# A change to a kernel

A Trainium2 kernel in Tile. Each change is traced through the code before it is run; then its result is given, and at the end why.

## The reference

~~~python
import jax, jax.numpy as jnp
from jax import lax
import numpy as np
D_MODEL = 2048
BATCH = 1
SEQ = 512
DEPTH = 1
CTX_LEN = 256
GRID_W = 64
N_HEADS = 8
N_KV_HEADS = 2
HEAD_DIM = 128
GROUP = N_HEADS // N_KV_HEADS
ATTN_WIDTH = N_HEADS * HEAD_DIM
KV_WIDTH = N_KV_HEADS * HEAD_DIM
CONV_WIDTH = D_MODEL - ATTN_WIDTH
CONV_GROUPS = 16
CONV_K = 3
IN_WIDTH = ATTN_WIDTH + 2 * KV_WIDTH + 3 * CONV_WIDTH
D_FF = 5632
ROPE_THETA = 10000.0
ROPE_AXIS_DIM = HEAD_DIM // 2
Q_BLOCK = 128
EPS = 1e-6
N_MOD = 6
kernel_name = "hybrid_gqa_shortconv_convffn_dit"
def rmsnorm(x, w):
    xf = x.astype(jnp.float32)
    y = xf * lax.rsqrt(jnp.mean(xf * xf, axis=-1, keepdims=True) + EPS)
    return (y * w.astype(jnp.float32)).astype(x.dtype)
def modulate(h, shift, scale):
    return h * (1.0 + scale[:, None, :]) + shift[:, None, :]
def dwconv3(x, w):
    xp = jnp.pad(x, ((0, 0), (1, 1), (0, 0)))
    return xp[:, :-2] * w[0] + xp[:, 1:-1] * w[1] + xp[:, 2:] * w[2]
def rope_axis(x, pos):
    half = ROPE_AXIS_DIM // 2
    freqs = ROPE_THETA ** (-jnp.arange(half, dtype=jnp.float32) / half)
    ang = pos.astype(jnp.float32)[:, None] * freqs[None, :]
    cos = jnp.cos(ang)[None, :, None, :]
    sin = jnp.sin(ang)[None, :, None, :]
    xf = x.astype(jnp.float32)
    x1, x2 = xf[..., :half], xf[..., half:]
    return jnp.concatenate([x1 * cos - x2 * sin, x2 * cos + x1 * sin], axis=-1)
def rope_2d(x, row, col):
    out = jnp.concatenate([rope_axis(x[..., :ROPE_AXIS_DIM], row),
                           rope_axis(x[..., ROPE_AXIS_DIM:], col)], axis=-1)
    return out.astype(x.dtype)
def split_proj(p):
    o = 0
    q = p[..., o:o + ATTN_WIDTH]; o += ATTN_WIDTH
    k = p[..., o:o + KV_WIDTH]; o += KV_WIDTH
    v = p[..., o:o + KV_WIDTH]; o += KV_WIDTH
    cb = p[..., o:o + CONV_WIDTH]; o += CONV_WIDTH
    cc = p[..., o:o + CONV_WIDTH]; o += CONV_WIDTH
    ch = p[..., o:o + CONV_WIDTH]
    return q, k, v, cb, cc, ch
def heads(t, n_heads):
    b, n = t.shape[:2]
    return t.reshape(b, n, n_heads, HEAD_DIM)
def attend(qb, k, v):
    b, nq = qb.shape[:2]
    qg = qb.reshape(b, nq, N_KV_HEADS, GROUP, HEAD_DIM)
    s = jnp.einsum('bqkgd,bskd->bkgqs', qg, k,
                   preferred_element_type=jnp.float32) * (HEAD_DIM ** -0.5)
    p = jax.nn.softmax(s, axis=-1).astype(v.dtype)
    o = jnp.einsum('bkgqs,bskd->bqkgd', p, v)
    return o.reshape(b, nq, ATTN_WIDTH)
def short_conv(cb, cc, ch, w):
    return cb * dwconv3(cc * ch, w)
def merge_groups(attn, conv, aon, con, w_o):
    return jnp.concatenate([rmsnorm(attn, aon), rmsnorm(conv, con)], axis=-1) @ w_o
def conv_ffn(h, w_up, w_conv, w_down):
    u = dwconv3(h @ w_up, w_conv)
    a, g = u[..., :D_FF], u[..., D_FF:]
    return (jax.nn.silu(g) * a) @ w_down
def setup_inputs(seed: int = 0) -> dict:
    key = jax.random.key(seed)
    ks = jax.random.split(key, 20)
    f32 = jnp.float32
    nrm = lambda k, s, sc: jax.random.normal(k, s, f32) * sc
    return {
        "x": nrm(ks[0], (BATCH, SEQ, D_MODEL), 1.0),
        "c": nrm(ks[1], (BATCH, D_MODEL), 1.0),
        "ctx": nrm(ks[2], (BATCH, CTX_LEN, D_MODEL), 1.0),
        "c_ctx": nrm(ks[3], (D_MODEL,), 1.0),
        "w_ada": nrm(ks[4], (DEPTH, D_MODEL, N_MOD * D_MODEL), 0.5 * D_MODEL ** -0.5),
        "b_ada": nrm(ks[5], (DEPTH, N_MOD * D_MODEL), 0.01),
        "norm1_w": 1.0 + nrm(ks[6], (DEPTH, D_MODEL), 0.02),
        "w_in": nrm(ks[7], (DEPTH, D_MODEL, IN_WIDTH), D_MODEL ** -0.5),
        "q_norm_w": 1.0 + nrm(ks[8], (DEPTH, HEAD_DIM), 0.02),
        "k_norm_w": 1.0 + nrm(ks[9], (DEPTH, HEAD_DIM), 0.02),
        "conv_w": nrm(ks[10], (DEPTH, CONV_K, CONV_WIDTH), CONV_K ** -0.5),
        "attn_out_norm_w": 1.0 + nrm(ks[11], (DEPTH, ATTN_WIDTH), 0.02),
        "conv_out_norm_w": 1.0 + nrm(ks[12], (DEPTH, CONV_WIDTH), 0.02),
        "w_o": nrm(ks[13], (DEPTH, D_MODEL, D_MODEL), D_MODEL ** -0.5),
        "norm2_w": 1.0 + nrm(ks[14], (DEPTH, D_MODEL), 0.02),
        "w_ffn_up": nrm(ks[15], (DEPTH, D_MODEL, 2 * D_FF), D_MODEL ** -0.5),
        "ffn_conv_w": nrm(ks[16], (DEPTH, CONV_K, 2 * D_FF), CONV_K ** -0.5),
        "w_ffn_down": nrm(ks[17], (DEPTH, D_FF, D_MODEL), D_FF ** -0.5),
        "final_norm_w": 1.0 + nrm(ks[18], (D_MODEL,), 0.02),
    }
def reference(x, c, ctx, c_ctx, w_ada, b_ada, norm1_w, w_in, q_norm_w, k_norm_w,
              conv_w, attn_out_norm_w, conv_out_norm_w, w_o, norm2_w,
              w_ffn_up, ffn_conv_w, w_ffn_down, final_norm_w):
    b, n, _ = x.shape
    rows = n // GRID_W
    row = jnp.repeat(jnp.arange(rows, dtype=jnp.int32), GRID_W)
    col = jnp.tile(jnp.arange(GRID_W, dtype=jnp.int32), rows)
    nb = n // Q_BLOCK
    xs, cs = x, ctx
    for i in range(DEPTH):
        last = i == DEPTH - 1
        mod = jax.nn.silu(c) @ w_ada[i] + b_ada[i]
        mod_c = jax.nn.silu(c_ctx)[None, :] @ w_ada[i] + b_ada[i]
        sh1, sc1, g1, sh2, sc2, g2 = jnp.split(mod, N_MOD, axis=-1)
        csh1, csc1, cg1, csh2, csc2, cg2 = jnp.split(mod_c, N_MOD, axis=-1)
        h = modulate(rmsnorm(xs, norm1_w[i]), sh1, sc1)
        hc = modulate(rmsnorm(cs, norm1_w[i]), csh1, csc1)
        q, k, v, cb, cc, ch = split_proj(h @ w_in[i])
        qc, kc, vc, cbc, ccc, chc = split_proj(hc @ w_in[i])
        q = rope_2d(rmsnorm(heads(q, N_HEADS), q_norm_w[i]), row, col)
        k = rope_2d(rmsnorm(heads(k, N_KV_HEADS), k_norm_w[i]), row, col)
        v = heads(v, N_KV_HEADS)
        kc = rmsnorm(heads(kc, N_KV_HEADS), k_norm_w[i])
        vc = heads(vc, N_KV_HEADS)
        k_all = jnp.concatenate([kc, k], axis=1)
        v_all = jnp.concatenate([vc, v], axis=1)
        q_blocks = q.reshape(b, nb, Q_BLOCK, N_HEADS, HEAD_DIM).swapaxes(0, 1)
        attn = lax.map(lambda qb: attend(qb, k_all, v_all), q_blocks)
        attn = attn.swapaxes(0, 1).reshape(b, n, ATTN_WIDTH)
        conv = short_conv(cb, cc, ch, conv_w[i])
        xs = xs + g1[:, None, :] * merge_groups(attn, conv, attn_out_norm_w[i],
                                                  conv_out_norm_w[i], w_o[i])
        if not last:
            qc = rmsnorm(heads(qc, N_HEADS), q_norm_w[i])
            attn_c = attend(qc, kc, vc)
            conv_c = short_conv(cbc, ccc, chc, conv_w[i])
            cs = cs + cg1[:, None, :] * merge_groups(attn_c, conv_c, attn_out_norm_w[i],
                                                       conv_out_norm_w[i], w_o[i])
        h2 = modulate(rmsnorm(xs, norm2_w[i]), sh2, sc2)
        xs = xs + g2[:, None, :] * conv_ffn(h2, w_ffn_up[i], ffn_conv_w[i], w_ffn_down[i])
        if not last:
            hc2 = modulate(rmsnorm(cs, norm2_w[i]), csh2, csc2)
            cs = cs + cg2[:, None, :] * conv_ffn(hc2, w_ffn_up[i], ffn_conv_w[i], w_ffn_down[i])
    return rmsnorm(xs, final_norm_w)
_drawn_inputs = setup_inputs
def setup_inputs(seed=0):
    import zlib
    import numpy as np
    out = dict(_drawn_inputs(seed))
    spreads = {}
    factors = {'b_ada': 3.565,
     'norm1_w': 7.475,
     'q_norm_w': 8.0,
     'k_norm_w': 8.0,
     'attn_out_norm_w': 8.0,
     'conv_out_norm_w': 8.0,
     'norm2_w': 8.0,
     'final_norm_w': 2.844}
    for name, (base, spread) in spreads.items():
        noise = np.random.default_rng([zlib.crc32(name.encode()), seed]).standard_normal(out[name].shape)
        drawn = base * np.exp(spread * noise) if base else spread * noise
        out[name] = __import__('jax').numpy.asarray(drawn.astype(out[name].dtype))
    for name, factor in factors.items():
        out[name] = (out[name] * factor).astype(out[name].dtype)
    return out
~~~

## The kernel

This version passes the check below. Parts that the changes do not touch are left out, as marked.

~~~python
import math
from contextlib import ExitStack
import numpy as np
import concourse.bass as bass
import concourse.tile as tile
from concourse import mybir
from concourse._compat import with_exitstack
F32 = mybir.dt.float32
F32R = mybir.dt.float32r
AF = mybir.ActivationFunctionType
ALU = mybir.AluOpType
MUL, ADD, SUB, POW = ALU.mult, ALU.add, ALU.subtract, ALU.pow
P = 128
D = 2048
KT = D // P
T = 512
NT = T // P
C = 256
S = T + C
H = 8
HKV = 2
GRID_W = 64
DFF = 5632
FT = DFF // P
CH = 4
EPS = 1e-6
# ... lines 27 to 41 left out
def tile_hybrid_block(ctx: ExitStack, tc: tile.TileContext, a: dict, out: bass.AP):
    nc = tc.nc
    pe, act, dve, pool, sp = nc.tensor, nc.scalar, nc.vector, nc.gpsimd, nc.sync
    PS = bass.MemoryType.PSUM
    cp = ctx.enter_context(tc.tile_pool(name="cp", bufs=1))
    sm = ctx.enter_context(tc.tile_pool(name="sm", bufs=4))
    wp = ctx.enter_context(tc.tile_pool(name="wp", bufs=3))
    hx = ctx.enter_context(tc.tile_pool(name="hx", bufs=40))
    tp = ctx.enter_context(tc.tile_pool(name="tp", bufs=7))
    dp = ctx.enter_context(tc.tile_pool(name="dp", bufs=1, space=bass.MemoryType.DRAM))
    def big(name):
        return hx.tile([P, T], F32, tag="hx", name=name)
# ... lines 54 to 62 stand in the diff
    ones = cp.tile([P, P], F32, name="ones")
    dve.memset(ones, 1.0)
    half = cp.tile([P, 8], F32, name="half")
    dve.memset(half, -0.5)
    sel = cp.tile([P, H, H], F32, name="sel")
    dve.memset(sel, 0.0)
    for h in range(H):
        dve.memset(sel[:, h, h:h + 1], 1.0)
    mod = cp.tile([P, 96], F32, name="mod")
    modc = cp.tile([P, 32], F32, name="modc")
    sil = cp.tile([P, D], F32, name="sil")
    rstd_c = cp.tile([P, T], F32, name="rstd_c")
    junk = cp.tile([P, 2 * T], F32, name="junk")
    accs = junk[:, T:]
    kraw = [junk[:, :T], cp.tile([P, T], F32, name="kraw1")]
    cacc, rcx = rstd_c[:, :C], rstd_c[:, C:]
    acca, rstd_a = kraw
# ... lines 80 to 85 stand in the diff
        wl = wp.tile([P, 1024], F32, tag="wl", name="wl")
        act.copy(r(wh[:, :n]), wr[:, :n])
# ... lines 88 to 100 stand in the diff
        return split_w(wr, n, eng)
    def mm3(ps, wh, wl, xh, xl, start, stop):
# ... lines 103 to 141 stand in the diff
        v = sm.tile([P, 16], F32, tag="rv", name="rv")[:, :n]
        dve.tensor_scalar(out=v, in0=src, scalar1=1.0 / width, scalar2=EPS, op0=MUL, op1=ADD)
        q = sm.tile([P, 16], F32, tag="rq", name="rq")[:, :n]
        for i in range(0, n, 8):
            e = min(i + 8, n)
            pool.tensor_tensor(out=q[:, i:e], in0=v[:, i:e], in1=half[:, :e - i], op=POW)
# ... lines 148 to 154 left out
    def spread(q, nt, psb):
        pe.matmul(psb, ones, diag(q, nt), start=True, stop=True)
    def rstd_sums(acc, nt, width, ps):
        for t in range(nt):
            pe.matmul(ps[:, 2 * t:2 * t + 2], acc[:, t * P:(t + 1) * P], ones[:, :2],
                      start=True, stop=True)
        return rstd_cols(ps[:, 0:2 * nt:2], nt, width)
    def rstd_spread(q, nt, ps, dst):
        spread(q, nt, ps[:, :nt * P])
        act.copy(dst, ps[:, :nt * P])
    def shift_split(t, bias, hi, lo):
        act.activation(r(hi), t, AF.Identity, bias=bias)
        dve.scalar_tensor_tensor(out=r(lo), in0=t, scalar=bias, in1=hi, op0=ADD, op1=SUB)
    def conv3(dst, src, w, w0, w1, w2):
        act.activation(dst, src, AF.Identity, scale=w1)
# ... lines 170 to 174 left out
    def add_square(acc, src, first, n=T, eng=None):
        if first:
            act.activation(acc, src, AF.Square)
        else:
            s = tmp("sq", n)
            act.activation(s, src, AF.Square)
            (eng or pool).tensor_tensor(out=acc, in0=acc, in1=s, op=ADD)
    arx = ctx.enter_context(ExitStack())
    arp = arx.enter_context(tc.tile_pool(name="arp", bufs=3, side="right"))
    def ar_tile():
        return arp.tile([P, 1024], F32, tag="ar", name="ar")
    def wr_tile():
        return wp.tile([P, 1024], F32, tag="wr", name="wr", bufs=4)
    psx = ctx.enter_context(ExitStack())
# ... lines 189 to 257 stand in the diff
            pool.tensor_tensor(out=qraw[i], in0=qraw[i], in1=rx, op=MUL)
# ... lines 259 to 270 stand in the diff
    ab = ctx.enter_context(ExitStack())
    kvp = ab.enter_context(tc.tile_pool(name="kvp", bufs=1, reuse_waits="tile"))
    cs = kvp.tile([P, T], F32, name="cs")
    sn = kvp.tile([P, T], F32, name="sn")
    Kh = [kvp.tile([P, S], F32, name=f"Kh{i}") for i in range(HKV)]
# ... lines 276 to 278 left out
    qs = kvp.tile([P, NT, H], F32, name="qs")
    qsn = kvp.tile([P, NT, H], F32, name="qsn")
    qb = kvp.tile([P, H], F32, name="qb")
    rest = list(range(32, 48)) + list(range(64, 80)) + list(range(48, 64))
    def ada2(n, tile_, eng=None):
# ... lines 284 to 290 stand in the diff
        for hf in range(2):
            wh, wl = load_w(a["w_in"][m, :, hf * 1024:(hf + 1) * 1024], 1024, eng)
            for kk in range(8):
                k = hf * 8 + kk
                sl = slice(kk * P, (kk + 1) * P)
                mm3(ps, wh[:, sl], wl[:, sl], hh[k], hl[k], k == 0, k == KT - 1)
                if parts and k in parts:
                    parts[k]()
        return ps
    def conv_mid(pc, ph):
        c = tmp("cc")
        act.copy(c, pc)
        dve.tensor_tensor(out=c, in0=c, in1=ph, op=MUL)
        return c
    def conv_out(g, c, pb):
# ... lines 306 to 312 stand in the diff
    with tc.tile_pool(name="scp", bufs=1, reuse_waits="tile") as scp:
        qacc = scp.tile([P, 2, H], F32, tag="qacc", name="qacc")
        shb, dgs = {}, {}
        def shift_diag(i):
            dgs[i] = [diag(mod[:, o:o + 4], 4) for o in (8 * i, 8 * i + 4)]
# ... lines 318 to 323 left out
        def shift_dot(i, h):
            wr = ar_tile()
            fetch(wr, a["w_qt"][h, :, 1024 * i:1024 * (i + 1)])
            dve.tensor_tensor_reduce(out=wr, in0=wr, in1=shb[i], op0=MUL, op1=ADD, scale=1.0,
                                     scalar=0.0, accum_out=qacc[:, i, h:h + 1])
        def ctx_stat(k):
            x = tmp("cx")
# ... lines 331 to 337 stand in the diff
            sp.dma_start(out=cs, in_=a["cos"])
            sp.dma_start(out=sn, in_=a["sin"])
            act.activation(cs, cs, AF.Identity, scale=w)
            act.activation(sn, sn, AF.Identity, scale=w)
        def rope(src, dst, eng):
            t2 = tmp("r2")
# ... lines 344 to 349 left out
        def head_sums(sqs, n):
# ... lines 351 to 354 left out
            rows = tmp("rows", n)
            act.copy(rows[:nh], ps[:nh, :n])
            return rows
        def head_cols(rows, nh, n):
            pt = psum("ht")
# ... lines 360 to 365 left out
        def mm3_half(ps, i, wh, wl, xh, xl, k):
            o = half_bank(ps, i)
            first, last = k == 0 and i == 0, k == KT - 1 and i == 1
# ... lines 369 to 390 left out
        def ctx_h(k2):
            x = tmp("cx")
            x2 = x.rearrange("p (a n) -> p a n", a=2)
            sp.dma_start(out=x2, in_=a["ctx"][:, 2 * k2:2 * k2 + 2])
            hi, lo = tmp("chi"), tmp("clo")
            for kk in range(2):
                k = k2 * 2 + kk
                dve.scalar_tensor_tensor(out=x2[:, kk], in0=x2[:, kk],
                                         scalar=modc[:, 16 + k:17 + k], in1=rcx, op0=MUL, op1=MUL)
                shift_split(x2[:, kk], modc[:, k:k + 1], half_bank(hi, kk), half_bank(lo, kk))
            hcs[k2] = (hi, lo) + load_w(a["w_kv"][k2], 1024)
        def ctx_kv(k2):
            if k2 == 0:
                v_["ck"], v_["cv"] = psum("ck"), psum("cv")
            pck, pcv = v_["ck"], v_["cv"]
            hi2, lo2, wh, wl = hcs.pop(k2)
            for kk in range(2):
                k = k2 * 2 + kk
                hi, lo = half_bank(hi2, kk), half_bank(lo2, kk)
                for i in range(HKV):
                    sl = slice(kk * 512 + i * P, kk * 512 + (i + 1) * P)
                    mm3_half(pck, i, wh[:, sl], wl[:, sl], hi, lo, k)
                sl = slice(kk * 512 + 256, kk * 512 + 512)
                for t in range(C // P):
                    ts = slice(t * P, (t + 1) * P)
                    mm3_half(pcv, t, hi[:, ts], lo[:, ts], wh[:, sl], wl[:, sl], k)
# ... lines 417 to 468 left out
        def q_b(h):
            if h == 0:
                v_["hr"] = psum("qr")
            pe.matmul(v_["hr"][:H, :], sel[:, h, :], qsq[h], start=h == 0, stop=h == H - 1)
        QE = (pool, dve)
        stats = [lambda k=k: ctx_stat(k) for k in range(KT // 2)]
        cq = []
        for k in range(KT):
            for j in (16 + k, k):
                if j not in joined:
# ... lines 479 to 488 stand in the diff
                        lst.pop(0)()
            ada2(min(na, 2), ar_tile)
            ada2(na - 2, ar_tile, pool)
        def q_bias():
            dve.tensor_tensor(out=qb[:, :NQ], in0=qacc[:, 0, :NQ], in1=qacc[:, 1, :NQ], op=ADD)
        acts = {}
        def at(s, f):
            acts.setdefault(s, []).append(f)
# ... lines 497 to 507 left out
        TIMES = (0,3,7,4,9)
# ... lines 509 to 511 left out
        at(1, lambda: shift_row(0))
        at(TIMES[1] - 1, lambda: shift_diag(1))
        at(TIMES[1], lambda: shift_row(1))
        at(TIMES[2], q_bias)
        at(1, k_a)
        at(2, k_b)
# ... lines 518 to 529 stand in the diff
            at(s, lambda h=h: q_b(h))
        kst = []
        for i in range(HKV):
            act.copy(kraw[i], g0[i])
            s = tmp("ksq")
            act.activation(s, g0[i], AF.Square)
# ... lines 536 to 538 left out
        ps, c = [], None
        for s in range(16):
            m = 7 if s == 0 else (20, 28, 12)[(s - 1) % 3] + 2 + (s - 1) // 3
            p_ = project(m, psum("pj"), eng=pool if s < 8 or s % 2 else None)
# ... lines 543 to 559 left out
    with tc.tile_pool(name="psS", bufs=2, space=PS, reuse_waits="tile") as psS, \
            tc.tile_pool(name="psB", bufs=1, space=PS, reuse_waits="tile") as psB, \
            tc.tile_pool(name="pp", bufs=4, reuse_waits="tile") as pp:
        def psum(name, bufs=1):
            return psB.tile([P, T], F32, tag=name, name=name, bufs=bufs)
        ah, al = [], []
        units = [(h, pr) for h in range(H) for pr in range(2)]
        qhl, probs, pts = {}, {}, {}
        def split_q(h):
            qh, ql = tmp("qh"), tmp("ql")
            act.copy(r(qh), qraw[h])
            pool.tensor_tensor(out=r(ql), in0=qraw[h], in1=qh, op=SUB)
            qhl[h] = (qh, ql)
        def scores(u):
# ... lines 574 to 577 left out
            for tt in range(2):
                t = pr * 2 + tt
                ts = slice(t * P, (t + 1) * P)
                sc = psS.tile([P, 2 * T], F32, tag="sc", name="sc")
                for o, n in ((0, T), (T, C)):
                    sl = slice(o, o + n)
                    pe.matmul(sc[:, sl], r(qh[:, ts]), r(Kh[kv][:, sl]), start=True, stop=False)
                    pe.matmul(sc[:, sl], r(qh[:, ts]), r(Kl[kv][:, sl]), start=False, stop=False)
                    pe.matmul(sc[:, sl], r(ql[:, ts]), r(Kh[kv][:, sl]), start=False, stop=True)
                st = sm.tile([P, 4], F32, tag="st4", name="st4", bufs=8)
                dve.reduce_max(out=st[:, 0:1], in_=sc[:, :S], axis=mybir.AxisListType.X)
                dve.tensor_tensor(out=st[:, 1:2], in0=st[:, 0:1], in1=qsn[:, t, h:h + 1], op=MUL)
                p_ = pp.tile([P, S], F32, tag="p", name="p")
# ... lines 591 to 600 stand in the diff
            pt = psum("pt", 2)
            for kk in range(2):
                for tt in range(2):
                    k = k2 * 2 + kk
                    pe.transpose(pt[:, kk * 256 + tt * P:kk * 256 + (tt + 1) * P],
                                 Pn[tt][:, k * P:(k + 1) * P], ident)
            ph, pl = big("ph"), big("pl")
            act.copy(r(ph), pt)
            dve.tensor_tensor(out=r(pl), in0=pt, in1=ph, op=SUB)
            pts[u, k2] = (ph, pl)
        po_ = {}
        def values(u, k2):
            h, pr = units[u]
            kv = h // (H // HKV)
            if k2 == 0:
                po_[u] = psum("po")[:, :256]
            po = po_[u]
            ph, pl = pts.pop((u, k2))
            for kk in range(2):
                k = k2 * 2 + kk
                vs = slice(kv * P, (kv + 1) * P)
                mm3(po, Vh[:, k, vs], Vl[:, k, vs], ph[:, kk * 256:(kk + 1) * 256],
                    pl[:, kk * 256:(kk + 1) * 256], k == 0, k == S // P - 1)
            if k2 < 2:
                return
            if pr == 0:
                ah.append(big("ah"))
# ... lines 628 to 652 stand in the diff
        for t in range(NT):
            pe.transpose(pt[:, t * H:(t + 1) * H], qrow[:H, t * P:(t + 1) * P], ident[:H, :H])
        for t in range(NT):
# ... lines 656 to 722 stand in the diff
    def psum(name):
        return psD.tile([P, T], F32, tag="ps", name=name)
# ... lines 725 to 738 stand in the diff
                                 op0=MUL, op1=MUL)
        dve.tensor_tensor(out=x, in0=ps, in1=x, op=ADD)
        add_square(accs, x, m == 0, eng=dve if m > 12 else pool)
        xs.append(x)
        ada2(1, wr_tile)
        if m < 4:
            hi = fp.tile([P, T], F32, tag="hid", name="fh")
            lo = fp.tile([P, T], F32, tag="hid", name="fl")
        else:
            hi, lo = big("hh"), big("hl")
        sc = mod[:, 64 + m:65 + m]
        act.activation(r(hi), x, AF.Identity, scale=sc)
# ... lines 751 to 756 stand in the diff
        conv3(ua, pa, T, col("ffn_conv_w", i), col("ffn_conv_w", 88 + i),
              col("ffn_conv_w", 176 + i))
        conv3(ug, pg, T, col("ffn_conv_w", 44 + i), col("ffn_conv_w", 132 + i),
              col("ffn_conv_w", 220 + i))
        act.activation(ug, ug, AF.Silu)
# ... lines 762 to 782 left out
    rows = {}
# ... lines 784 to 789 left out
    def bias_dot(i, n):
        wr = wr_tile()
# ... lines 792 to 796 left out
    st = None
    for k in range(KT):
        wh, wl = load_w(a["w_u0"][k], 6 * P, pool)
        for i in range(6):
            sl = slice(i * P, (i + 1) * P)
            mm3(g0[i], wh[:, sl], wl[:, sl], hh[k], hl[k], k == 0, k == KT - 1)
        if k == 0:
            st = psum("st")
# ... lines 805 to 817 left out
    hh, hl = [f[0] for f in fin], [f[1] for f in fin]
# ... lines 819 to 821 left out
        for p_ in (i, 3 + i):
# ... lines 823 to 828 left out
    def up(m):
        ps = psum("up")
        for hf in range(2):
            wh, wl = load_w(a["w_up"][m, :, hf * 1024:(hf + 1) * 1024], 1024)
            for kk in range(8):
                k = hf * 8 + kk
# ... lines 835 to 841 stand in the diff
            for mm in range(2):
                m = m2 * 2 + mm
                ps = psum("dn")[:, :n]
                for kk in range(CH):
                    sl = slice((mm * CH + kk) * P, (mm * CH + kk + 1) * P)
                    hi, lo = hid[c * CH + kk]
                    mm3(ps, wh[:, sl], wl[:, sl], hi[:, ts], lo[:, ts], kk == 0, kk == CH - 1)
# ... lines 849 to 856 stand in the diff
        pg = up(FT + i)
        hid.append(gate(i, pa, pg))
# ... lines 859 to 885 stand in the diff
def _layout(inputs):
    i = {k: np.asarray(v) for k, v in inputs.items()}
    d = {}
    d["x"] = i["x"][0].T.reshape(KT, P, T).transpose(1, 0, 2)
    d["ctx"] = i["ctx"][0].T.reshape(KT, P, C).transpose(1, 0, 2)
# ... lines 891 to 893 left out
    w_in = i["w_in"][0]
# ... lines 895 to 908 left out
    cs = []
# ... lines 910 to 916 left out
    hf = P // 4
# ... lines 918 to 941 left out
~~~

## The check

Each version is built for the chip and then run in the instruction-level simulator with its race detector on. The run must end, and the outputs must be finite and agree with the reference within bounds. A version can fail by a data race, a semaphore race, a deadlock, NaN or inf, wrong values, a read of memory that it has not written, or a refusal by the build. The simulator fills memory that was never written with NaN and refuses most reads of bytes that still belong to an earlier tile. Tile gives a tile its slot at its first write; tiles of one tag take their slots in the order in which the code first writes them, while other ready work may be reordered; a deadlock over slots is found when the kernel is built.

## Change 1, to the kernel above

~~~diff
--- before.py
+++ after.py
@@ -54,9 +54,7 @@
     def tmp(name, n=T):
         return tp.tile([P, T], F32, tag="t", name=name)[:, :n]
     cols = cp.tile([P, NCOL], F32, name="cols")
-    sp.dma_start(out=cols, in_=a["cols"])
     ident = cp.tile([P, P], F32, name="ident")
-    sp.dma_start(out=ident, in_=a["ident"])
     def col(name, i):
         o = COFF[name] + i
         return cols[:, o:o + 1]
@@ -80,6 +78,7 @@
     xp = dp.tile([P, KT, T], F32, name="xp")
     yd = dp.tile([P, 8, T], F32, name="yd")
     warm = sm.tile([P, 8], F32, tag="warm", name="warm", bufs=1)
+    act.activation(warm, ones[:, :8], AF.Silu)
     pool.tensor_tensor(out=warm, in0=ones[:, :8], in1=half, op=POW)
     def split_w(wr, n, eng=None):
         wh = wp.tile([P, 1024], F32, tag="wh", name="wh")
@@ -88,13 +87,21 @@
         (eng or dve).tensor_tensor(out=r(wl[:, :n]), in0=wr[:, :n], in1=wh[:, :n], op=SUB)
         return wh, wl
     behind = [None]
-    def fetch_w(dst, src):
-        behind[0] = sp.dma_start(out=dst, in_=src).ins.name
-    def fetch(dst, src):
-        i = sp.dma_start(out=dst, in_=src).ins
+    strict = [True]
+    def pace(i):
         if behind[0] is not None:
             tc.add_manual_dep(i, behind[0], mybir.DependencyInfo(
                 mybir.DependencyClass.NoSync, mybir.DependencyReason.DATA), reason="pace")
+    def fetch_w(dst, src):
+        i = sp.dma_start(out=dst, in_=src).ins
+        if strict[0]:
+            pace(i)
+        behind[0] = i.name
+    def fetch(dst, src):
+        i = sp.dma_start(out=dst, in_=src).ins
+        pace(i)
+        if strict[0]:
+            behind[0] = i.name
     def load_w(src, n, eng=None):
         wr = wp.tile([P, 1024], F32, tag="wr", name="wr", bufs=4)
         fetch_w(wr[:, :n], src)
@@ -103,39 +110,48 @@
         pe.matmul(ps, r(wh), r(xh), start=start, stop=False)
         pe.matmul(ps, r(wh), r(xl), start=False, stop=False)
         pe.matmul(ps, r(wl), r(xh), start=False, stop=stop)
-    def matvec(src, s, dst, tile_, eng=None, add=None):
-        acc = sm.tile([P, 2], F32, tag="acc", name="acc")
-        for i in range(2):
+    late = []
+    def row_dots(j, tile_, w, fn):
+        n = D // w
+        for i in range(n):
             wr = tile_()
-            fetch(wr, src[:, 1024 * i:1024 * (i + 1)])
-            si = s[:, i * 1024:(i + 1) * 1024]
-            if eng is None:
-                dve.tensor_tensor_reduce(out=wr, in0=wr, in1=si, op0=MUL, op1=ADD,
-                                         scale=1.0, scalar=0.0, accum_out=acc[:, i:i + 1])
-            else:
-                eng.tensor_tensor(out=wr, in0=wr, in1=si, op=MUL)
-                act.activation(wr, wr, AF.Identity, accum_out=acc[:, i:i + 1])
-        if add is None:
-            dve.tensor_tensor(out=dst, in0=acc[:, 0:1], in1=acc[:, 1:2], op=ADD)
+            fetch(wr, a["w_ada"][j, :, w * i:w * (i + 1)])
+            if i == 0:
+                while late:
+                    late.pop(0)()
+            fn(wr, slice(i * w, (i + 1) * w), i, i == n - 1)
+    def chain_dot(dst, j, s, acc, out=None):
+        def fn(wr, si, i, last):
+            dve.tensor_tensor_reduce(out=wr if out is None else out[:, :wr.shape[-1]],
+                                     in0=wr, in1=s[:, si], op0=MUL, op1=ADD, scale=1.0,
+                                     scalar=acc[:, i - 1:i] if i else col("b_ada", j),
+                                     accum_out=dst[:, j:j + 1] if last else acc[:, i:i + 1])
+        return fn
+    def part_dot(s, acc, eng):
+        def fn(wr, si, i, last):
+            eng.tensor_tensor(out=wr, in0=wr, in1=s[:, si], op=MUL)
+            act.activation(wr, wr, AF.Identity, accum_out=acc[:, i:i + 1])
+        return fn
+    def part_sum(dst, j, acc, n):
+        o = dst[:, j:j + 1]
+        dve.scalar_tensor_tensor(out=o, in0=acc[:, 0:1], scalar=acc[:, 1:2],
+                                 in1=col("b_ada", j), op0=ADD, op1=ADD)
+        if n == 4:
+            dve.scalar_tensor_tensor(out=o, in0=acc[:, 2:3], scalar=acc[:, 3:4], in1=o,
+                                     op0=ADD, op1=ADD)
+    def ada(j, s, dst, tile_, eng=None, w=1024):
+        acc = sm.tile([P, 4], F32, tag="acc", name="acc")
+        if eng is None:
+            row_dots(j, tile_, w, chain_dot(dst, j, s, acc))
         else:
-            dve.scalar_tensor_tensor(out=dst, in0=acc[:, 0:1], scalar=acc[:, 1:2], in1=add,
-                                     op0=ADD, op1=ADD)
-    def ada(j, s, dst, tile_, eng=None):
-        matvec(a["w_ada"][j], s, dst, tile_, eng, col("b_ada", j))
-    def ada_pair(j, tile_):
-        acc = sm.tile([P, 4], F32, tag="acc4", name="acc4")
-        for i in range(2):
-            wr = tile_()
-            fetch(wr, a["w_ada"][j, :, 1024 * i:1024 * (i + 1)])
-            si = slice(i * 1024, (i + 1) * 1024)
-            dve.tensor_tensor_reduce(out=junk, in0=wr, in1=sil[:, si], op0=MUL, op1=ADD,
-                                     scale=1.0, scalar=0.0, accum_out=acc[:, i:i + 1])
-            pool.tensor_tensor(out=wr, in0=wr, in1=silc[:, si], op=MUL)
-            act.activation(wr, wr, AF.Identity, accum_out=acc[:, 2 + i:3 + i])
-        for o, dst in ((0, mod), (2, modc)):
-            dve.scalar_tensor_tensor(out=dst[:, j:j + 1], in0=acc[:, o:o + 1],
-                                     scalar=acc[:, o + 1:o + 2], in1=col("b_ada", j),
-                                     op0=ADD, op1=ADD)
+            row_dots(j, tile_, w, part_dot(s, acc, eng))
+            part_sum(dst, j, acc, D // w)
+    def ada_pair(j, tile_, w=1024):
+        acc = sm.tile([P, 8], F32, tag="acc8", name="acc8")
+        f = chain_dot(mod, j, sil, acc, junk)
+        g = part_dot(silc, acc[:, 4:], pool)
+        row_dots(j, tile_, w, lambda *x: (f(*x), g(*x)))
+        part_sum(modc, j, acc[:, 4:], D // w)
     def scale1(dst, w):
         dve.tensor_scalar(out=dst, in0=dst, scalar1=1.0, scalar2=w, op0=ADD, op1=MUL)
     def rstd_cols(src, n, width):
@@ -189,69 +205,79 @@
     psA = psx.enter_context(tc.tile_pool(name="psA", bufs=8, space=PS, reuse_waits="tile"))
     def psum(name):
         return psA.tile([P, T], F32, tag="ps", name=name)
-    def load_silu(dst, src):
-        rows = [wr_tile() for _ in range(2)]
-        for i in range(2):
-            sp.dma_start(out=rows[i][0:1, :],
-                         in_=src[i * 1024:(i + 1) * 1024].rearrange("(o k) -> o k", o=1))
-        for j in range(4):
-            ps = psum("cb")
-            pe.matmul(ps, ones[0:1, :], rows[j // 2][0:1, (j % 2) * T:(j % 2 + 1) * T],
-                      start=True, stop=True)
-            act.activation(dst[:, j * T:(j + 1) * T], ps, AF.Silu)
     order = ctx.enter_context(ExitStack())
     order.enter_context(tc.manual_schedule(engines={mybir.EngineType.PE}))
     hh = [big(f"hh{k}") for k in range(KT)]
     hl = [big(f"hl{k}") for k in range(KT)]
     qraw = [None] * H
     NQ = 7
-    joined = set(range(1,32,2))
+    joined = set(range(0))
     slx = ctx.enter_context(ExitStack())
     slp = slx.enter_context(tc.tile_pool(name="slp", bufs=1, side="right"))
     silc = slp.tile([P, D], F32, name="silc")
     with tc.tile_pool(name="xpl", bufs=16) as xpl:
-        load_silu(sil, a["c"])
+        rows = [wr_tile() for _ in range(2)]
+        for i in range(2):
+            sp.dma_start(out=rows[i][0:1, :],
+                         in_=a["c_ctx"][i * 1024:(i + 1) * 1024].rearrange("(o k) -> o k", o=1))
+        for i in range(2):
+            h = slice(i * 1024, (i + 1) * 1024)
+            sp.dma_start(out=sil[:, h],
+                         in_=a["c"][h].rearrange("(o k) -> o k", o=1).broadcast_to([P, 1024]))
+            act.activation(sil[:, h], sil[:, h], AF.Silu)
+        for j in range(4):
+            ps = psum("cb")
+            pe.matmul(ps, ones[0:1, :], rows[j // 2][0:1, (j % 2) * T:(j % 2 + 1) * T],
+                      start=True, stop=True)
+            act.activation(silc[:, j * T:(j + 1) * T], ps, AF.Silu)
         xt = []
         acc, rx = kraw[1], rstd_c
-        def mod1(j):
+        def mod1(j, *src):
             if j in joined:
-                ada_pair(j, ar_tile)
+                ada_pair(j, *src)
             else:
-                ada(j, sil, mod[:, j:j + 1], ar_tile)
+                ada(j, sil, mod, src[0], None, *src[1:])
         def load_x(k):
             if k < KT:
                 x = xpl.tile([P, T], F32, tag="x", name="x")
                 fetch(x, a["x"][:, k])
                 xt.append(x)
         g0 = [psum(f"g0_{i}") for i in range(NQ)]
-        load_x(0)
-        load_x(1)
-        add_square(acc, xt[0], True)
-        sq = 1
+        late += [lambda: sp.dma_start(out=cols, in_=a["cols"])]
+        sq = 0
+        NAQ = 12
+        def g0src(k):
+            return (lambda: big('aq'), 512) if k < NAQ else (ar_tile,)
+        XK, SK, PK = ({0:2,8:2,9:2,10:2},12,(14,5))
         for k in range(KT):
             sc = mod[:, 16 + k:17 + k]
-            mod1(16 + k)
+            if not k:
+                mod1(16, *g0src(0))
+                load_x(0)
+                sp.dma_start(out=ident, in_=a["ident"])
+                ws = load_w(a["w_g0"][0], NQ * P, dve)
             scale1(sc, col("norm1_w", k))
             x = xt[k]
             act.activation(r(hh[k]), x, AF.Identity, scale=sc)
             dve.scalar_tensor_tensor(out=r(hl[k]), in0=x, scalar=sc, in1=hh[k], op0=MUL, op1=SUB)
-            wh, wl = load_w(a["w_g0"][k], NQ * P, pool)
-            for _ in range(2 if k in (1, 2, 3, 4, 5) else 1):
+            wh, wl = ws
+            if k + 1 < KT:
+                ws = load_w(a["w_g0"][k + 1], NQ * P, pool)
+                mod1(17 + k, *g0src(k + 1))
+            for _ in range(XK.get(k, 1)):
                 load_x(len(xt))
             while sq < len(xt) - 1 or sq < KT and len(xt) == KT:
-                add_square(acc, xt[sq], False, eng=dve)
+                add_square(acc, xt[sq], sq == 0, eng=dve)
                 sq += 1
             for i in range(NQ):
                 sl = slice(i * P, (i + 1) * P)
                 mm3(g0[i], wh[:, sl], wl[:, sl], hh[k], hl[k], k == 0, k == KT - 1)
-                if k == KT - 3 and i == 3:
+                if (k, i) == PK:
                     rstd_spread(q, NT, st, rx)
-            if k == 0:
-                load_silu(silc, a["c_ctx"])
-            if k == KT - 6:
+            if k == SK:
                 st = psum("st")
                 q = rstd_sums(acc, NT, D, st)
-        mod1(0)
+        mod1(0, ar_tile)
         for i in range(NQ):
             qraw[i] = big(f"q{i}")
             act.copy(qraw[i], g0[i])
@@ -259,12 +285,14 @@
         g0 = [psum(f"g1_{i}") for i in range(8)]
         for k in range(KT):
             if k + 1 < KT:
-                mod1(k + 1)
+                mod1(k + 1, ar_tile)
             t = tmp("hm")
             dve.scalar_tensor_tensor(out=t, in0=xt[k], scalar=mod[:, 16 + k:17 + k], in1=rx,
                                      op0=MUL, op1=MUL)
             shift_split(t, mod[:, k:k + 1], hh[k], hl[k])
             wh, wl = load_w(a["w_g1"][k], 8 * P, pool)
+            if k == 0:
+                strict[0] = False
             for i in range(8):
                 sl = slice(i * P, (i + 1) * P)
                 mm3(g0[i], wh[:, sl], wl[:, sl], hh[k], hl[k], k == 0, k == KT - 1)
@@ -284,7 +312,7 @@
         for _ in range(n):
             if rest:
                 j = rest.pop(0)
-                ada(j, sil, mod[:, j:j + 1], tile_, eng)
+                ada(j, sil, mod, tile_, eng)
                 if j >= 64:
                     scale1(mod[:, j:j + 1], col("norm2_w", j - 64))
     def project(m, ps, parts=None, eng=None):
@@ -306,7 +334,7 @@
         u = tmp("cu")
         conv3(u, c, T, col("conv_w", g), col("conv_w", 8 + g), col("conv_w", 16 + g))
         dve.tensor_tensor(out=u, in0=u, in1=pb, op=MUL)
-        add_square(accs, u, g == 0)
+        add_square(accs, u, g == 0, eng=dve if g == 7 else pool)
         if g < 7:
             sp.dma_start(out=yd[:, g], in_=u)
         return u
@@ -331,7 +359,7 @@
             sp.dma_start(out=x.rearrange("p (a n) -> p a n", a=2), in_=a["ctx"][:, 2 * k:2 * k + 2])
             add_square(rstd_c, x, k == 0)
         def ada_c(j):
-            ada(j, silc, modc[:, j:j + 1], ar_tile)
+            ada(j, silc, modc, ar_tile)
             if j >= 16:
                 scale1(modc[:, j:j + 1], col("norm1_w", j - 16))
         def tables(w):
@@ -479,10 +507,12 @@
                     cq.append(lambda j=j: ada_c(j))
                 elif j >= 16:
                     scale1(modc[:, j:j + 1], col("norm1_w", j - 16))
+        CN = 10
         dots = [lambda i=i, h=h: shift_dot(i, h) for i in range(2) for h in range(NQ)]
-        plan = [(4,0,2,0),(4,0,2,0),(0,3,2,0),(0,4,1,0),(0,2,1,0),(0,2,1,0),(0,2,1,0),(0,1,2,0),(0,0,2,0),(0,0,2,0)]+[(0,0,0,2)]*6
+        plan = [(4,0,0),(4,0,0),(0,3,0),(0,4,0),(0,2,0),(0,2,0),(0,2,0),(0,1,0),(0,0,0),(0,0,0)]+[(0,0,2)]*6
         def slot_fill(s):
-            ns, nd, nc_, na = plan[s]
+            ns, nd, na = plan[s]
+            nc_ = -(-len(cq) // (CN - s)) if s < CN else 0
             for lst, n in ((stats, ns), (dots, nd), (cq, nc_)):
                 for _ in range(n):
                     if lst:
@@ -518,12 +548,12 @@
         at(4, k_c)
         at(2, stat_a)
         at(3, stat_b)
-        CS = TIMES[3]
-        for k2 in range(KT // 2):
-            at(CS + k2, lambda k2=k2: ctx_kv(k2))
-            at(CS + k2 - 1, lambda k2=k2: ctx_h(k2))
+        CSL = [5,6,7,8,9,10,11,12]
+        for k2, sl in enumerate(CSL):
+            at(sl, lambda k2=k2: ctx_kv(k2))
+            at(sl - 1, lambda k2=k2: ctx_h(k2))
         for i, f in enumerate((ctx_a, ctx_b, ctx_c, ctx_d)):
-            at(CS + 7 + i, f)
+            at(CSL[-1] + i, f)
         for h in range(H):
             s = min(TIMES[4] + h, 15)
             at(s - 1, lambda h=h: q_a(h))
@@ -591,10 +621,7 @@
                 act.activation(p_, sc[:, :S], AF.Exp, bias=st[:, 1:2], scale=qs[:, t, h:h + 1],
                                accum_out=st[:, 2:3])
                 dve.reciprocal(st[:, 3:4], st[:, 2:3])
-                if tt:
-                    act.activation(p_, p_, AF.Identity, scale=st[:, 3:4])
-                else:
-                    dve.tensor_scalar(out=p_, in0=p_, scalar1=st[:, 3:4], scalar2=None, op0=MUL)
+                dve.tensor_scalar(out=p_, in0=p_, scalar1=st[:, 3:4], scalar2=None, op0=MUL)
                 probs[u].append(p_)
         def transposed(u, k2):
             Pn = probs[u]
@@ -628,25 +655,25 @@
                 al.append(big("al"))
             hi, lo = ah[h], al[h]
             ts = slice(pr * 256, (pr + 1) * 256)
-            add_square(acca[:, ts], po, h == 0, 256)
+            add_square(acca[:, ts], po, h == 0, 256, eng=dve if u > 13 else pool)
             act.activation(r(hi[:, ts]), po, AF.Identity, scale=col("attn_out_norm_w", h))
             dve.scalar_tensor_tensor(out=r(lo[:, ts]), in0=po, scalar=col("attn_out_norm_w", h),
                                      in1=hi[:, ts], op0=MUL, op1=SUB)
         ch_, cl_, oc_ = [], [], {}
         def conv_half(m, part):
             if part == 0:
-                oc_[m] = (psum("pt", 2) if m == KT - 2 else psum("oc"),) + load_w(a["w_o"][m, :, 1024:], 1024, pool)
+                oc_[m] = (psum("pt", 2) if m == KT - 1 else psum("oc"),) + load_w(a["w_o"][m, :, 1024:], 1024, pool)
             ps, wh, wl = oc_[m]
-            for k in ((0, 1, 2), (3, 4, 5), (6, 7))[part]:
+            for k in (2 * part, 2 * part + 1):
                 sl = slice(k * P, (k + 1) * P)
                 mm3(ps, wh[:, sl], wl[:, sl], ch_[k], cl_[k], k == 0, k == 7)
-            if part < 2:
+            if part < 3:
                 return
-            xr = (cs, sn)[m % 2]
+            xr, t = (cs, sn)[m % 2], tmp("co")
             sp.dma_start(out=xr, in_=a["x"][:, m])
-            dve.scalar_tensor_tensor(out=ps, in0=ps, scalar=mod[:, 32 + m:33 + m], in1=rstd_c,
+            dve.scalar_tensor_tensor(out=t, in0=ps, scalar=mod[:, 32 + m:33 + m], in1=rstd_c,
                                      op0=MUL, op1=MUL)
-            dve.tensor_tensor(out=xr, in0=ps, in1=xr, op=ADD)
+            pool.tensor_tensor(out=xr, in0=t, in1=xr, op=ADD)
             sp.dma_start(out=xp[:, m], in_=xr)
         split_q(0)
         pt = psum("pt", 2)
@@ -656,67 +683,90 @@
             q = rstd_cols(pt[:, t * H:(t + 1) * H], H, P)
             dve.tensor_scalar(out=qs[:, t, :], in0=q, scalar1=P ** -0.5, scalar2=None, op0=MUL)
             dve.tensor_scalar(out=qsn[:, t, :], in0=q, scalar1=-(P ** -0.5), scalar2=None, op0=MUL)
-        pc = project(27, psum("pt", 2), {8: lambda: scores(0)})
         ys = []
         for g in range(0, 8, 2):
             yt = ar_tile()
             n = 2 if g < 6 else 1
             sp.dma_start(out=yt[:, :n * T].rearrange("p (a n) -> p a n", a=n), in_=yd[:, g:g + n])
             ys += [yt[:, :T], yt[:, T:]]
-        split_q(1)
-        ph = project(35, psum("po"), {6: lambda: scores(1)})
-        c = conv_mid(pc, ph)
-        pb = project(19, psum("oc"), {
-            3: lambda: transposed(0, 0),
-            5: lambda: transposed(0, 1),
-            6: lambda: values(0, 0),
-            7: lambda: transposed(0, 2),
-            8: lambda: values(0, 1),
-            9: lambda: scores(2),
-            10: lambda: values(0, 2),
-            11: lambda: transposed(1, 0),
-            13: lambda: transposed(1, 1),
-            14: lambda: values(1, 0),
-            15: lambda: transposed(1, 2)})
-        ys[7] = conv_out(7, c, pb)
-        values(1, 1)
-        for g in range(8):
+        def conv_prep(g):
             hi, lo = big("ch"), big("cl")
             act.activation(r(hi), ys[g], AF.Identity, scale=col("conv_out_norm_w", g))
             dve.scalar_tensor_tensor(out=r(lo), in0=ys[g], scalar=col("conv_out_norm_w", g),
                                      in1=hi, op0=MUL, op1=SUB)
             ch_.append(hi)
             cl_.append(lo)
-        for u in range(2, len(units)):
-            ada2(1, ar_tile)
+        pc = project(27, psum("pt", 2))
+        split_q(1)
+        ph = project(35, psum("po"), {6: lambda: scores(0)})
+        c = conv_mid(pc, ph)
+        pb = psum("oc")
+        def gate_conv(part):
+            hf = part // 4
+            if part % 4 == 0:
+                oc_["b"] = load_w(a["w_in"][19, :, hf * 1024:(hf + 1) * 1024], 1024)
+            wh, wl = oc_["b"]
+            for k in (2 * part, 2 * part + 1):
+                sl = slice(k % 8 * P, (k % 8 + 1) * P)
+                mm3(pb, wh[:, sl], wl[:, sl], hh[k], hl[k], k == 0, k == KT - 1)
+            if part < 7:
+                conv_prep(part)
+            else:
+                ys[7] = conv_out(7, c, pb)
+                conv_prep(7)
+        def conv_sums():
+            oc_["q"] = rstd_sums(accs, NT, 1024, psum("pt", 2))
+        def conv_spread():
+            rstd_spread(oc_["q"], NT, psum("pt", 2), rstd_c)
+        fill = [lambda i=i: gate_conv(i) for i in range(8)]
+        fill += [lambda m=m, i=i: conv_half(m, i) for m in range(KT) for i in range(4)]
+        def step():
+            fill.pop(0)()
+        step()
+        step()
+        step()
+        nu = len(units)
+        hooks = {(1,7): conv_sums, (2,4): conv_spread}
+        extra = [()]*2+[(0,),(0,1)]*7
+        def hook(u, i):
+            if (u, i) in hooks:
+                hooks[u, i]()
+        for u in range(nu):
             transposed(u, 0)
-            if u == 2:
-                values(1, 2)
-            if u + 1 < len(units):
+            hook(u, 0)
+            step()
+            if u:
+                values(u - 1, 2)
+            hook(u, 1)
+            if u + 1 < nu:
                 scores(u + 1)
-            if u % 2 == 0 and units[u][0] + 1 < H:
-                split_q(units[u][0] + 1)
+            hook(u, 2)
+            step()
+            hook(u, 3)
             transposed(u, 1)
             values(u, 0)
-            if u == 2:
-                q = rstd_sums(accs, NT, 1024, psum("pt", 2))
-            conv_half(u - 2, 0)
+            hook(u, 4)
+            step()
+            hook(u, 5)
             transposed(u, 2)
+            step()
+            hook(u, 6)
             values(u, 1)
-            conv_half(u - 2, 1)
-            values(u, 2)
-            if u == 2:
-                rstd_spread(q, NT, psum("pt", 2), rstd_c)
-            conv_half(u - 2, 2)
-            if u % 2:
-                ada2(1, ar_tile, pool)
-        for m in range(KT - 2, KT):
-            for part in range(3):
-                conv_half(m, part)
+            hook(u, 7)
+            if u % 2 == 1 and units[u][0] + 2 < H:
+                split_q(units[u][0] + 2)
+            for e in extra[u]:
+                ada2(1, ar_tile, (None, pool)[e])
+        step()
+        values(nu - 1, 2)
+        step()
+        step()
+        step()
         st = psum("po")
         qa = rstd_sums(acca, NT, 1024, st)
         qat = sm.tile([P, 4], F32, tag="qat", name="qat", bufs=1)
         dve.tensor_copy(qat, qa)
+        step()
     ab.close()
     arx.close()
     psD = ctx.enter_context(tc.tile_pool(name="psD", bufs=8, space=PS, reuse_waits="tile"))
@@ -725,14 +775,7 @@
     xsp = ctx.enter_context(tc.tile_pool(name="xsp", bufs=16, reuse_waits="tile"))
     fp = ctx.enter_context(tc.tile_pool(name="fp", bufs=8, reuse_waits="tile"))
     xs, hh, hl = [], [], []
-    for m in range(KT):
-        ps = psum("oa")
-        wh, wl = load_w(a["w_o"][m, :, :1024], 1024, pool)
-        for k in range(8):
-            sl = slice(k * P, (k + 1) * P)
-            mm3(ps, wh[:, sl], wl[:, sl], ah[k], al[k], k == 0, k == 7)
-        if m == 0:
-            rstd_spread(qat, NT, psum("st"), rstd_a)
+    def merge(m, ps):
         x = xsp.tile([P, T], F32, tag="xs", name="xs")
         sp.dma_start(out=x, in_=xp[:, m])
         dve.scalar_tensor_tensor(out=ps, in0=ps, scalar=mod[:, 32 + m:33 + m], in1=rstd_a,
@@ -751,6 +794,19 @@
         dve.scalar_tensor_tensor(out=r(lo), in0=x, scalar=sc, in1=hi, op0=MUL, op1=SUB)
         hh.append(hi)
         hl.append(lo)
+    prev = None
+    for m in range(KT):
+        ps = psum("oa")
+        wh, wl = load_w(a["w_o"][m, :, :1024], 1024, pool)
+        for k in range(8):
+            sl = slice(k * P, (k + 1) * P)
+            mm3(ps, wh[:, sl], wl[:, sl], ah[k], al[k], k == 0, k == 7)
+        if m == 1:
+            rstd_spread(qat, NT, psum("st"), rstd_a)
+        if m:
+            merge(m - 1, prev)
+        prev = ps
+    merge(KT - 1, prev)
     ada2(100, wr_tile)
     def gate(i, pa, pg):
         ua, ug = tmp("ua"), tmp("ug")
@@ -835,7 +891,8 @@
                 sl = slice(kk * P, (kk + 1) * P)
                 mm3(ps, wh[:, sl], wl[:, sl], hh[k], hl[k], k == 0, k == KT - 1)
         return ps
-    def down(c, ts=slice(0, T), last=False):
+    tail = []
+    def down(c, ts=slice(0, T), last=False, hooks={}):
         n = ts.stop - ts.start
         for m2 in range(KT // 2):
             wh, wl = load_w(a["w_dn"][c, :, m2 * 1024:(m2 + 1) * 1024], 1024)
@@ -849,8 +906,17 @@
                 x = xs[m][:, ts]
                 dve.scalar_tensor_tensor(out=x, in0=ps, scalar=mod[:, 80 + m:81 + m],
                                          in1=x, op0=MUL, op1=ADD)
-                if last:
-                    add_square(accs[:, ts], x, m == 0, n, eng=dve if m > 12 else pool)
+                if not last:
+                    continue
+                if m < KT - 2:
+                    add_square(accs[:, ts], x, m == 0, n, eng=dve if m > 11 else pool)
+                else:
+                    tail.append(tmp("sq", n))
+                    act.activation(tail[-1], x, AF.Square)
+                if on_pool(m):
+                    act.activation(x, x, AF.Identity, scale=col("final_norm_w", m))
+            for f in hooks.get(m2, ()):
+                f()
     g2 = [80 + j for j in range(16)]
     for i in range(3, FT):
         pa = up(i)
@@ -859,27 +925,50 @@
         for _ in range(4):
             if g2:
                 j = g2.pop(0)
-                ada(j, sil, mod[:, j:j + 1], wr_tile)
+                ada(j, sil, mod, wr_tile)
         if i % CH == 2 and i > CH:
             down(i // CH - 1)
-    rf = rstd_c
-    for hf in range(2):
-        ts = slice(hf * 256, (hf + 1) * 256)
-        down(FT // CH - 1, ts, True)
-        st = psum("st")
-        rstd_spread(rstd_sums(accs[:, ts], 2, D, st), 2, st, rf[:, ts])
+    fin_ = {}
+    def on_pool(m):
+        return m // 2 in (1, 4, 6)
+    def final_sums(i):
+        parts = [accs[:, i * 256:(i + 1) * 256]] + tail[2 * i:2 * i + 2]
+        st = [psum("st") for _ in range(2)]
+        v = sm.tile([P, 2], F32, tag="fv", name="fv")
+        for n, p_ in enumerate(parts):
+            for t in range(2):
+                pe.matmul(st[t][:, :2], p_[:, t * P:(t + 1) * P], ones[:, :2],
+                          start=n == 0, stop=n == len(parts) - 1)
+        for t in range(2):
+            dve.tensor_scalar(out=v[:, t:t + 1], in0=st[t][:, :1], scalar1=1.0 / D, scalar2=EPS,
+                              op0=MUL, op1=ADD)
+        fin_[i] = sm.tile([P, 2], F32, tag="fq", name="fq")
+        pool.tensor_tensor(out=fin_[i], in0=v, in1=half[:, :2], op=POW)
+    def final_spread(i):
+        fin_[i] = psum("rf")[:, :256], rstd_c[:, i * 256:(i + 1) * 256], fin_[i]
+        ps, rf, q = fin_[i]
+        spread(q, 2, ps)
+        act.copy(rf, ps)
+    def final_out(i):
+        ts = slice(i * 256, (i + 1) * 256)
+        ps, rf, _ = fin_[i]
         for m2 in range(KT // 2):
             t = tmp("of").rearrange("p (a n) -> p a n", a=2)
             for mm in range(2):
                 m = m2 * 2 + mm
                 x = xs[m][:, ts]
-                if m2 % 3 == 2:
-                    act.activation(x, x, AF.Identity, scale=col("final_norm_w", m))
-                    pool.tensor_tensor(out=t[:, mm], in0=x, in1=rf[:, ts], op=MUL)
+                if on_pool(m):
+                    pool.tensor_tensor(out=t[:, mm], in0=x, in1=rf, op=MUL)
                 else:
                     dve.scalar_tensor_tensor(out=t[:, mm], in0=x, scalar=col("final_norm_w", m),
-                                             in1=rf[:, ts], op0=MUL, op1=MUL)
+                                             in1=ps, op0=MUL, op1=MUL)
             sp.dma_start(out=out[:, 2 * m2:2 * m2 + 2, ts], in_=t)
+    down(FT // CH - 1, slice(0, 256), True)
+    down(FT // CH - 1, slice(256, 512), True,
+         {1: [lambda: final_sums(0)], 3: [lambda: final_spread(0), lambda: final_out(0)]})
+    final_sums(1)
+    final_spread(1)
+    final_out(1)
 def _pk(w, m_tiles):
     k, m = w.shape
     return w.reshape(k // P, P, m_tiles, m // m_tiles).transpose(2, 1, 0, 3)
~~~

### Trace

1. The diff in order.
- `cols` and `ident` DMAs move later. `cols` goes into the `late` list, `ident` into the first k trip.
- `warm` gains a Silu on ScalarE.
- `fetch`/`fetch_w` share `pace` and `strict` (NoSync ordering only).
- `matvec` becomes `row_dots`, `chain_dot`, `part_dot`, `part_sum`, with `acc` [P,4] and `acc8`.
- `load_silu` is inlined; `joined` is empty; the first 12 ada rows use four 512-wide `hx` tiles.
- The g0 loop preloads weights one trip ahead; `SK`, `PK` and `XK` set stat and x timing.
- `cq` is spread over `CN = 10` slots; `CSL` moves the context work one slot later.
- Softmax scaling is all on VectorE.
- `conv_half` gets four parts; projection 19 becomes `gate_conv`; a `fill` list is advanced by `step()`, and hooks `(1,7)` and `(2,4)` place `conv_sums` and `conv_spread`.
- `merge` runs one trip late; the final norm is split into `final_sums`, `final_spread`, `final_out`.

2. Is `cols` read before it is written? The first `mod1(16, *g0src(0))` reaches `row_dots`; at i = 0 it fetches, runs `late.pop(0)()`, and only then calls `fn`, whose `col("b_ada", j)` reads it. `scale1(sc, col("norm1_w", k))` is later still. `ident` is written in the same k = 0 trip before its transposes. `warm` reads `ones`, memset earlier. All closed by code order.

3. Does the chained dot index correctly? With w = 512, n = 4: i = 0 starts from `col("b_ada", j)` and writes `acc[:, 0:1]`; i = 1 starts from acc 0 and writes acc 1; i = 2 writes acc 2; i = 3 starts from acc 2 and writes `dst[:, j:j + 1]`. With w = 1024, i = 1 is last and starts from acc 0. The sum holds bias plus all parts. A [P,1] operand as a scalar is one that the Trainium skill describes for VectorE; whether this builder call takes one as the starting value is not stated there.

4. Can the `aq` tiles exhaust `hx`? There are 40 slots. At k = 11, 24 hold `hh`/`hl`, leaving 16 for `aq` tiles that free after their reduce. Later 32 + 8 `qraw` = 40. It fits.

5. Are the `modc` columns ready for the moved `ctx_h`? `cq` holds 32 items in the order 16+k, k. Per slot: 4, 4, 3, 3, 3, 3, 3, 3, 3, 3, so cumulative 4, 8, 11, 14, 17, 20, 23, 26, 29, 32. `ctx_h(k2)` runs at slot 4 + k2 and needs 4(k2 + 1): 4 at slot 4, 16 at slot 7, 32 at slot 11. All met. `ctx_a..d` run at slots 12 to 15, inside `range(16)`.

6. Do `ada2` counts still cover the gates? Six slots give 12, and `extra` gives 7 × 3 = 21, so 33 in all: 32..47, 64..79, and one of 48..63. `merge` reads `mod[:, 64 + m]`, which is finished.

7. Does `fill` come out even? It holds 8 + 16·4 = 72 entries. Steps: 3 before the loop, four in each of 16 units = 64, then 1 + 3 + 1 = 5 after it. 3 + 64 + 5 = 72, so no pop from an empty list.

8. Does `hx` hold while `gate_conv` runs? Each part finishes two k, freeing `hh`/`hl` pairs (4 slots), and `conv_prep` takes 2. Two more slots are free from `qraw[0]` and `qraw[1]`. `transposed(0, 0)` follows three steps, with about 2 + 12 − 6 = 8 slots. No shortage appears. `pb` in "oc" is released by `conv_out` at part 7, before `conv_half(0, 0)` takes the bank.

9. Is `rstd_c` right when `conv_half` reads it? The read is in part 3: `in1=rstd_c` in `dve.scalar_tensor_tensor(out=t, in0=ps, scalar=mod[:, 32 + m:33 + m], in1=rstd_c`. The writer is `conv_spread`, `rstd_spread(oc_["q"], NT, psum("pt", 2), rstd_c)`, at hook (2,4). Counting steps by hand:
- before the loop: gate 0, 1, 2;
- u = 0: gate 3, 4, 5, 6;
- u = 1: gate 7, `conv_half(0,0)`, `(0,1)`, `(0,2)`; then hook (1,7) runs `conv_sums`;
- u = 2: first `step()` after `hook(u, 0)` is entry 11, which is `conv_half(0, 3)`.

Hook (2,4) comes after `values(u, 0)`, two steps into u = 2. So `conv_half(0, 3)` is written in code ahead of the spread.

10. Does anything else put the convolution's rstd in `rstd_c` earlier, or do dependencies move the read after the write? The only printed spread of the convolution's `accs` sums is `conv_spread`. Before it the buffer serves `cacc, rcx = rstd_c[:, :C], rstd_c[:, C:]`: in columns 0..255 `add_square(rstd_c, x, k == 0)` accumulates context squares, and 256..511 hold the context rstd. Tile takes the dependency from code order, so the spread's copy into `rstd_c` waits for the VectorE read: a write after a read. The read gets the context data on every schedule. It is ordered, so no race; the bytes are written, so no NaN and no unwritten read.

11. How large is the error? `conv_half(0, 3)` multiplies output channels 0..127 for all 512 tokens, adds x, and stores `xp[:, 0]`. The true factor is the inverse rms of a product of three projections whose inputs carry `norm1_w` scaled by 7.475, so it is far below 1. The stale factor is the context's rstd near 1, or a sum of squares well above 1. With `conv_out_norm_w` scaled by 8 the wrong term dominates those channels, and `merge(0, ...)` reloads `xp[:, 0]` into `xs`, which feeds the second norm and the final one. m = 1 reaches part 3 at entry 15, the first step of u = 3, after the spread, so only m = 0 is wrong.

12. Remaining places. `rstd_spread(qat, ...)` at m == 1 precedes `merge(0)`: ordered rightly. `final_sums` adds `accs` and two `tail` tiles for squares m = 14, 15, with `start` only on the first per bank, and separate banks for t = 0, 1; `on_pool` m are scaled after the square. `final_out` reads one PSUM input per VectorE instruction, and GpSimd reads SBUF `rf`. These close.

13. The certain fault is step 9: `conv_half(0, 3)` uses `rstd_c` before `conv_spread` fills it, on every schedule. A refusal of the pointer start value in `chain_dot`, or a slot cycle through left-out lines, is only possible. The forecast is finite outputs that disagree with the reference.

Verdict before the run: it gives wrong values (chance of passing: 4 in 100).

### Result

The version gave wrong values.

~~~text
output 0 (1, 512, 2048): relative error 1.391e+00 (under 2e-2 is asked for); farthest at (0, 104, 96): 107.58645629882812 for -6.5088067054748535
~~~

## Trying a fix

Step 9 found this fault. The farthest element, (0, 104, 96), is channel 96, inside the channels 0..127 that `conv_half(0, 3)` stores; 107.586 for -6.509 and 1.391e+00 fit its stale `rstd_c`. `conv_spread` must come before entry 11, hence at (2,0), still after `conv_sums`.

~~~diff
--- before.py
+++ after.py
@@ -727,5 +727,5 @@
         step()
         nu = len(units)
-        hooks = {(1,7): conv_sums, (2,4): conv_spread}
+        hooks = {(1,7): conv_sums, (2,0): conv_spread}
         extra = [()]*2+[(0,),(0,1)]*7
         def hook(u, i):
~~~

`hook(u, 0)` runs before the first `step()` of u = 2, so every `conv_half` part 3 reads the spread factor. The sums at (1,7) follow entry 7, which adds the last square. The spread borrows a "pt" bank after `transposed(2, 0)`, and its diagonal likely takes one "t" tile beside four query tiles, within seven. The remaining risk is a slot cycle through left-out lines or a second value fault hidden by the first; both look small. Chance of passing: 91 in 100.

The patched version passed the check.

The pass confirms that the spread's place was the fault; the patched version was not run on a chip. The patch cures the fault and keeps the change. It gives up distance: of the PE work between sums and spread, only `transposed(2, 0)` is left. By the same count `conv_sums` could also stand at (1,3), after entry 7, with the spread at (1,7) or (2,0). The "t" tile count rests on left-out lines, and is marked "likely".

## Why change 1 failed

The rule comes from the code: a consumer must be written after its producer. Tile takes dependencies from code order, so a read written too early gets the buffer's older data, and another schedule would not cure it. The earlier kernel ran `rstd_spread` at `u == 2` before `conv_half(u - 2, 2)`, the part that read `rstd_c`, so every read followed the spread.

The trace in hindsight. Step 9 decided it, and its count holds. Step 10 is false in "in columns 0..255 `add_square(rstd_c, x, k == 0)` accumulates": the default `n=T` and the 512-wide `x` cover all 512 columns; only `cacc` names the first 256. Step 1's "`load_silu` is inlined" is true of `silc` alone: `sil` is now filled by a DMA with `broadcast_to` and a Silu in place. Step 4's count is for the wrong trip: `mod1(17 + k, *g0src(k + 1))` asks for the last `aq` tiles in trip k = 10, when 22 slots hold `hh`/`hl` and 18 are left; it still fits. None of this alters the finding. Step 10's words on what 256..511 hold, and step 11's size estimate, rest on left-out lines. Step 3's doubt is settled: the patched version keeps the pointer `scalar` and passed. Step 13's possible slot cycle is settled too, since the failing version already ran to an output. No second fault was named as certain, and the patched version's pass shows none.

To carry over. When work is moved into a queue advanced by `step()` with hooks keyed by unit and position, number the queue entries and check that each buffer's producing hook stands before the first entry that reads it, especially where the buffer was reused and holds valid older data.
